# A change to a kernel

A Trainium2 kernel in raw Bass. Each change is traced through the code before it is run; then its result is given, and at the end why.

## The inputs

From the reference program:

~~~python
D_MODEL = 1024
BATCH = 1
SEQ = 128
DEPTH = 2
DEC_BATCH = 1
DEC_SEQ = 512
PAST_LEN = 128
GRID_W = 64
H_A = 4
D_A = 64
H_B = 4
D_B = 128
CONV_K = 5
CHUNK = 64
H_C = 4
D_C = 128
WIN_R = 8
WIN_C = 16
N_EXPERTS = 16
D_EXPERT = 1024
EC_FACTOR = 2
Q_BLOCK = 128
ROPE_BASE = 10000.0
EPS = 1e-6
NEG = -1e30
W_A = H_A * 2 * D_A
W_B = H_B * D_B
W_C = H_C * D_C
SPLIT_SIZES = (W_A, W_A, W_A,
               W_B, W_B, W_B, W_B,
               2 * H_B, 2 * H_B,
               W_C, W_C, W_C,
               D_MODEL, D_MODEL, D_MODEL)
D_IN = 3 * W_A + 4 * W_B + 4 * H_B + 3 * W_C + 3 * D_MODEL
kernel_name = 'hybrid_diffusion_prefix_trunk_step'
_drawn_inputs = setup_inputs
def setup_inputs(seed: int = 0) -> dict:
    key = jax.random.key(seed)
    keys = iter(jax.random.split(key, 40))
    def nrm(shape, scale):
        return jax.random.normal(next(keys), shape, jnp.float32) * scale
    D = D_MODEL
    dt = jnp.exp(jax.random.uniform(next(keys), (DEPTH, 2, H_B), jnp.float32, math.log(1e-3), math.log(1e-1)))
    return {
        'x_prompt': nrm((BATCH, SEQ, D), 1.0),
        'x_sample': nrm((DEC_BATCH, DEC_SEQ, D), 1.0),
        'c': nrm((DEC_BATCH, D), 1.0),
        'cache_diff_k': nrm((DEC_BATCH, DEPTH, PAST_LEN, H_A, 2 * D_A), 1.0),
        'cache_diff_v': nrm((DEC_BATCH, DEPTH, PAST_LEN, H_A, 2 * D_A), 1.0),
        'cache_na_k': nrm((DEC_BATCH, DEPTH, PAST_LEN, H_C, D_C), 1.0),
        'cache_na_v': nrm((DEC_BATCH, DEPTH, PAST_LEN, H_C, D_C), 1.0),
        'state_delta': nrm((DEC_BATCH, DEPTH, 2, H_B, D_B, D_B), 0.1),
        'c_ctx': nrm((D,), 1.0),
        'w_ada': nrm((DEPTH, D, 6 * D), 0.5 * D ** -0.5),
        'b_ada': nrm((DEPTH, 6 * D), 0.02),
        'g_norm1': 1.0 + nrm((DEPTH, D), 0.02),
        'g_norm2': 1.0 + nrm((DEPTH, D), 0.02),
        'w_in': nrm((DEPTH, D, D_IN), D ** -0.5),
        'conv_w': nrm((DEPTH, CONV_K, 3 * W_B), CONV_K ** -0.5),
        'a_log': jnp.log(jax.random.uniform(next(keys), (DEPTH, 2, H_B), jnp.float32, 1.0, 16.0)),
        'dt_bias': jnp.log(jnp.expm1(dt)),
        'g_onorm': 1.0 + nrm((DEPTH, D_B), 0.02),
        'lam_qk': nrm((DEPTH, 4, D_A), 0.1),
        'g_subln': 1.0 + nrm((DEPTH, 2 * D_A), 0.02),
        'rpb': nrm((DEPTH, H_C, 2 * WIN_R - 1, 2 * WIN_C - 1), 0.1),
        'w_br_a': nrm((DEPTH, W_A, D), W_A ** -0.5),
        'w_br_b': nrm((DEPTH, W_B, D), W_B ** -0.5),
        'w_br_c': nrm((DEPTH, W_C, D), W_C ** -0.5),
        'w_out': nrm((DEPTH, D, D), D ** -0.5),
        'w_router': nrm((DEPTH, D, N_EXPERTS), D ** -0.5),
        'w_e_gate': nrm((DEPTH, N_EXPERTS, D, D_EXPERT), D ** -0.5),
        'w_e_up': nrm((DEPTH, N_EXPERTS, D, D_EXPERT), D ** -0.5),
        'w_e_down': nrm((DEPTH, N_EXPERTS, D_EXPERT, D), D_EXPERT ** -0.5),
        'g_final': 1.0 + nrm((D,), 0.02),
    }
def setup_inputs(seed=0):
    import zlib
    import numpy as np
    out = dict(_drawn_inputs(seed))
    spreads = {}
    factors = {'cache_na_k': 3.719,
     'cache_na_v': 3.182,
     'state_delta': 3.342,
     'g_norm2': 6.615,
     'g_onorm': 8.0,
     'g_subln': 8.0,
     'rpb': 64.0,
     'g_final': 8.555}
    for name, (base, spread) in spreads.items():
        noise = np.random.default_rng([zlib.crc32(name.encode()), seed]).standard_normal(out[name].shape)
        drawn = base * np.exp(spread * noise) if base else spread * noise
        out[name] = __import__('jax').numpy.asarray(drawn.astype(out[name].dtype))
    for name, factor in factors.items():
        out[name] = (out[name] * factor).astype(out[name].dtype)
    return out
~~~

## The kernel

This version passes the check below. Parts that the changes do not touch are left out, as marked.

~~~python
import math
from contextlib import ExitStack
import numpy as np
import concourse.bass as bass
from concourse import mybir
F32 = mybir.dt.float32
ALU = mybir.AluOpType
ACT = mybir.ActivationFunctionType
AX = mybir.AxisListType.X
P = 128
D = 1024
KD = D // P
DEPTH = 2
TS, TP = 512, 128
T = TS + TP
NT = T // P
NTS = TS // P
H = 4
BR = H * P
NE, DE = 16, 1024
SLS = 2 * TS // NE
SLP = 2 * TP // NE
SL = SLS + SLP
NPAIR = NE // 2
SLOTP = 32
NPT = NE * SLOTP // P
GRID_W = 64
GROWS = TS // GRID_W
WIN_R, WIN_C = 8, 16
CONV = 5
EPS = 1e-6
NEG = -1e30
RING = 3
PADW = T + 8
SEG = dict(qa=0, ka=512, va=1024, qb=1536, kb=2048, vb=2560, zb=3072, ab=3584,
           qc=3600, kc=4112, vc=4624, ga=5136, gb=6160, gc=7184)
V_BADA, V_G1, V_G2, V_CONV, V_GO, V_GS = 0, 48, 56, 64, 124, 125
V_ROWS = 126
UNITS_OF = dict(ada=1, fm=5, tm=5, br=5)
FILL = []
# ... lines 41 to 47 left out
SPILLED = [_f for _f in FILL if _f[0] not in ("ada", "fold")]
PLAN = [("ada", a) for a in range(4)] + [("qb", 0), ("kb", 0), ("vb", 0), ("zb", 0)]
PLAN += [_f for _f in FILL if _f[0] != "fold"]
PLAN += [("br" + b, i) for b in "abc" for i in (0, 1)] + [("wo", 0), ("wo", 1)]
def kind_of(name):
    return "ada" if name == "ada" else "tm" if name in ("va", "vc") else "br" if name.startswith("br") else "fm"
CHUNK_AT, UNIT_AT = {}, {}
# ... lines 55 to 58 left out
PRE_CHUNKS, PRE_UNITS = len(PLAN), _u
LAYER_UNITS = PRE_UNITS
MOE = []
# ... lines 62 to 68 left out
MOE_AT = {_m: _q for _q, _m in enumerate(MOE)}
NMOE = len(MOE)
LAYER_CHUNKS = PRE_CHUNKS + NMOE
FIRST_UNITS = KD + 2
SIDE_SLOTS = [(_e, _w) for _e in range(NE + 1) for _w in "dmu" if (_e < NE if _w == "u" else _e)]
PASSES = [range(0, 4), range(4, 6), range(6, 8)]
SIDE_WORK = []
# ... lines 76 to 85 left out
SIDE = [_s for _s in SIDE]
SIDE_NO = {_w: _i for _i, (_s, _w) in enumerate(SIDE)}
NGATHER = 3 * KD
XADDS = 10 + len(PASSES) * KD + 2
def side_at(slot):
    return [w for s, w in SIDE if s == slot]
def side_before(e):
    return sum(1 for s, w in SIDE if s != "rest" and s[0] < e)
assert PRE_CHUNKS % RING == 0 and NMOE % RING == 0
def moe_no(l, e, part):
    return l * NMOE + MOE_AT[e, part]
def unit_no(l, name, i=0, j=0):
    return FIRST_UNITS + l * LAYER_UNITS + UNIT_AT[name, i] + j
def chunk_no(l, name, i=0):
    return l * LAYER_CHUNKS + CHUNK_AT[name, i]
def chunk_used(c):
    l, q = c // LAYER_CHUNKS, c % LAYER_CHUNKS
    if q < PRE_CHUNKS:
        name, i = PLAN[q]
        return "unit_computed", unit_no(l, name, i) + UNITS_OF[kind_of(name)]
    return "moe_computed", l * NMOE + q - PRE_CHUNKS + 1
CST = {}
# ... lines 108 to 112 left out
CSTW = _at
def constants():
    c = np.zeros((P, CSTW), np.float32)
    def put(name, a):
        o, w = CST[name]
        c[:, o:o + w] = a.reshape(P, w)
# ... lines 119 to 144 left out
NSTAGE = 9
STAGED = [len(range(_d, 5 * len(SPILLED), NSTAGE)) for _d in range(NSTAGE)]
STEPS = (6, 3, 2, 2, 2, 2, 2, 2, 3, 2, 3, 2, 2, 2, 2, 4)
GAPS = {("l2", _j): 5 for _j in range(8)}
# ... lines 149 to 151 left out
def fill_units():
    units = []
    for name, i in FILL:
        if name == "ada":
            units.append((name, i, 0, 2))
        elif name == "fold":
            units.append((name, i, 0, 1))
        else:
            units += [(name, i, j, 8) for j in range(5)]
    return units
# ... lines 162 to 167 left out
        for _ in range(n):
# ... lines 169 to 177 left out
DRAINS = drains()
def stage_no(name, i, j):
    return 5 * SPILLED.index((name, i)) + j
GROUPS = [(0, 0), (1, 3), (0, 1), (1, 2), (0, 2), (1, 1), (0, 3), (1, 0), (0, 4), (1, 4)]
NG = len(GROUPS)
ADDS = [g in ((0, 2), (1, 1), (0, 3), (1, 0), (1, 4)) for g in GROUPS]
AUNITS = [(-1, NTS)] + [(h, qt) for h in range(H) for qt in range(NTS)]
NA = len(AUNITS)
NPV = 1 + H
class Signals(dict):
    def __init__(self, nc, ctx):
        super().__init__()
        self.nc, self.ctx = nc, ctx
    def __missing__(self, name):
        self[name] = self.ctx.enter_context(self.nc.semaphore(name))
        return self[name]
class Chain:
    def __init__(self, eng, sem):
        self.eng, self.sem, self.n = eng, sem, 0
    def mark(self, ins):
        ins.then_inc(self.sem, 1)
        self.n += 1
    def wait(self):
        self.eng.wait_ge(self.sem, self.n)
    def link(self, ins):
        self.mark(ins)
        self.wait()
def build(nc, A, O):
    with ExitStack() as ctx:
        sig = Signals(nc, ctx)
        def sb(name, words):
            return ctx.enter_context(nc.sbuf_tensor(name, [P, words], F32))
# ... lines 210 to 214 left out
        vcol = sb("vcol", V_ROWS)
        vrow = sb("vrow", P)
# ... lines 217 to 227 left out
        def C(name):
            o, w = CST[name]
            return cst[:, o:o + w]
        ident = C("ident")
        def at(off, shape):
            n = int(np.prod(shape))
            v = arena[:, off:off + n]
            if len(shape) == 2:
                v = v.rearrange("p (a b) -> p a b", a=shape[0])
            if len(shape) == 3:
                v = v.rearrange("p (a b c) -> p a b c", a=shape[0], b=shape[1])
            return v
# ... lines 240 to 246 left out
        NS = 23880
# ... lines 248 to 254 left out
        Q = [at(7680, (H, T)), xflat[:, 0:H * T].rearrange("p (h t) -> p h t", h=H)]
        K = [at(10240, (H, T)), xflat[:, H * T:2 * H * T].rearrange("p (h t) -> p h t", h=H)]
# ... lines 257 to 271 left out
        XES, XEP = at(0, (NE, KD, SLS)), at(8192, (NE, KD, SLOTP))
# ... lines 273 to 282 left out
        YP = [at(13824, (D,))] + [at(8192 + D * g, (D,)) for g in range(NPT - 1)]
        Ysc = [at(14848, (D,))] + [at(D * j, (D,)) for j in range(NPAIR - 1)]
        ST = hT[:, 0:7, :].rearrange("p k t -> p (k t)")[:, 0:NPAIR * TS].rearrange("p (j t) -> p j t", j=NPAIR)
        STP = hT[:, 7, 0:NPT * TP].rearrange("p (j t) -> p j t", j=NPT)
# ... lines 287 to 289 left out
        ps = [ctx.enter_context(nc.psum_tensor(f"unit{i}", [P, 512], F32)) for i in range(2)]
        W = [ctx.enter_context(nc.psum_tensor(f"work{i}", [P, 512], F32)) for i in range(6)]
        scr = nc.dram_tensor("rpb_scratch", [DEPTH, H * (2 * WIN_R - 1), GRID_W * (2 * GRID_W - 1)], F32).ap()
        spill = nc.dram_tensor("spill", [DEPTH, len(SPILLED), P, H * T], F32).ap()
        xspill = nc.dram_tensor("x_spill", [DEPTH, P, KD * T], F32).ap()
        RPW = 2 * GRID_W - 1
        rpt = vrow[0:H * (2 * WIN_R - 1), 0:RPW]
        def h4(ap):
            return ap[:, :].rearrange("p (h c) -> p h c", h=H)
        def tile_t(t):
            return slice(t * P, (t + 1) * P)
        GRP = ((0, slice(0, TS)), (1, slice(TS, T)))
# ... lines 302 to 316 left out
            def slot_free(c):
                if c >= RING:
                    name, value = chunk_used(c - RING)
                    sp.wait_ge(sig[name], value)
            def load(c, src, words=4096, n=512):
                slot_free(c)
                sp.dma_start(ring[:, c % RING, 0:words].rearrange("p (k n) -> p k n", n=n), src)\
                    .then_inc(sig[f"chunk{c % RING}_loaded"], 16)
            for l in range(DEPTH):
                win = A["w_in"][l].rearrange("(k p) n -> p k n", p=P)
                def load_plan(q):
                    name, i = PLAN[q]
                    c = chunk_no(l, name, i)
                    if name == "ada":
                        load(c, A["w_ada"][l].rearrange("(k p) n -> p k n", p=P)[:, :, 512 * i:512 * i + 512])
                    elif name == "wo":
                        load(c, A["w_out"][l].rearrange("(k p) n -> p k n", p=P)[:, :, 512 * i:512 * i + 512])
                    elif name.startswith("br"):
                        load(c, A["w_br_" + name[2]][l].rearrange("(k p) n -> p k n", p=P)[:, :, 512 * i:512 * i + 512],
                             2048)
                    else:
                        load(c, win[:, :, SEG[name] + 512 * i:SEG[name] + 512 * i + 512])
# ... lines 339 to 355 left out
                def spilled(name, i=0):
                    last = stage_no(name, i, 4)
                    for d in range(NSTAGE):
                        n = (last - d + NSTAGE) // NSTAGE
                        sp.wait_ge(sig[f"stage{d}_stored"], 16 * (l * STAGED[d] + n))
                def back(dst, name, i, done):
                    sp.dma_start(dst, spill[l, SPILLED.index((name, i))]).then_inc(sig[done], 16)
                def flat(x):
                    return x.rearrange("p a b -> p (a b)")
# ... lines 365 to 409 left out
        def _(pool):
            pool.dma_start(cst[:, :], A["consts"]).then_inc(sig["consts_loaded"], 16)
            for i, n in enumerate(("c", "c_ctx", "g_final")):
                src = A[n][0] if n == "c" else A[n]
                pool.dma_start(crow[8 * i:8 * i + 8, :], src.rearrange("(k p) -> k p", p=P))\
                    .then_inc(sig["cond_loaded"], 16)
            for l in range(DEPTH):
                if l:
                    pool.wait_ge(sig["x_added"], l * XADDS)
                rows = [(V_BADA, 48, A["b_ada"][l].rearrange("(m p) -> m p", p=P)),
                        (V_G1, 8, A["g_norm1"][l].rearrange("(m p) -> m p", p=P)),
                        (V_G2, 8, A["g_norm2"][l].rearrange("(m p) -> m p", p=P)),
                        (V_GO, 1, A["g_onorm"][l:l + 1, :]), (V_GS, 1, A["g_subln"][l:l + 1, :])]
                for r, n, src in rows:
                    pool.dma_start(vrow[r:r + n, :], src).then_inc(sig["vectors_loaded"], 16)
                for j in range(CONV):
                    pool.dma_start(vrow[V_CONV + 12 * j:V_CONV + 12 * j + 12, :],
                                   A["conv_w"][l, j].rearrange("(c p) -> c p", p=P)).then_inc(sig["vectors_loaded"], 16)
                pool.dma_start(al, A["a_log"][l].rearrange("d h -> (d h)").partition_broadcast(P))\
                    .then_inc(sig["small_loaded"], 16)
                pool.dma_start(dtb, A["dt_bias"][l].rearrange("d h -> (d h)").partition_broadcast(P))\
                    .then_inc(sig["small_loaded"], 16)
                pool.dma_start(lq, A["lam_qk"][l].rearrange("a d -> (a d)").partition_broadcast(P))\
                    .then_inc(sig["small_loaded"], 16)
                pool.dma_start(wab, A["w_in"][l].rearrange("(k p) n -> p k n", p=P)[:, :, SEG["ab"]:SEG["ab"] + 16])\
                    .then_inc(sig["small_loaded"], 16)
                pool.dma_start(wrt, A["w_router"][l].rearrange("(k p) n -> p k n", p=P)).then_inc(sig["small_loaded"], 16)
                for d in range(2):
                    pool.dma_start(state[d], A["state_delta"][0, l, d].rearrange("h k v -> k h v"))\
                        .then_inc(sig["state_loaded"], 16)
                pool.wait_ge(sig["qk_squared"], 2 * H * (l + 1))
                pool.wait_ge(sig["vectors_turned"], l + 1)
                pool.memset(rpt, 0.0).then_inc(sig["rpb_cleared"], 1)
                pool.wait_ge(sig["rpb_cleared"], l + 1)
                pool.dma_start(rpt[:, GRID_W - WIN_C:GRID_W + WIN_C - 1], A["rpb"][l].rearrange("h a b -> (h a) b"))\
                    .then_inc(sig["rpb_loaded"], 16)
                pool.wait_ge(sig["rpb_loaded"], 16 * (l + 1))
                pool.dma_start(scr[l].rearrange("r (c x) -> r c x", c=GRID_W),
                               rpt.unsqueeze(1).to_broadcast([H * (2 * WIN_R - 1), GRID_W, RPW]))\
                    .then_inc(sig["rpb_padded"], 16)
                pool.wait_ge(sig["delta_turned"], H * (l + 1))
                pool.wait_ge(sig["state_stored"], 32 * (l + 1))
                for i, (kk, vv) in enumerate((("cache_diff_k", "cache_diff_v"), ("cache_na_k", "cache_na_v"))):
                    pool.dma_start(ctok[i], A[kk][0, l]).then_inc(sig["cache_loaded"], 16)
                    pool.dma_start(cval[i], A[vv][0, l]).then_inc(sig["cache_loaded"], 16)
                pool.wait_ge(sig["rpb_padded"], 16 * (l + 1))
                for h in range(H):
                    b = bmt[h % 2]
                    if h == 1:
                        pool.wait_ge(sig["pv_computed"], NPV * (2 * l + 1))
                    if h >= 2:
                        pool.wait_ge(sig["bias_used"], NTS * (l * H + h - 1))
                    off = (l * H + h) * (2 * WIN_R - 1) * GRID_W * RPW + GRID_W - 1
                    src = bass.AP(scr.tensor, off, [[RPW - 1, GRID_W], [GRID_W * RPW, 2 * WIN_R - 1], [1, GRID_W]])
                    for rr in range(2):
                        pool.dma_start(b[rr * GRID_W:(rr + 1) * GRID_W, rr:rr + 2 * WIN_R - 1, :], src)\
                            .then_inc(sig[f"bias{h % 2}_loaded"], 16)
                    pool.wait_ge(sig[f"bias{h % 2}_loaded"], 32 * (l * H // 2 + h // 2 + 1))
                    b3 = b[:, 1:2 * WIN_R - 1, :]
                    pool.tensor_tensor(b3, b3, C("negm").unsqueeze(1).to_broadcast([P, 2 * WIN_R - 2, GRID_W]), ALU.add)\
                        .then_inc(sig["bias_ready"], 1)
        @block.tensor
        def _(pe):
# ... lines 473 to 475 left out
            def begin(n):
                if n >= 2:
                    pe.wait_ge(sig["unit_emptied"], n - 1)
                return ps[n % 2]
            def chunk_in(c):
                pe.wait_ge(sig[f"chunk{c % RING}_loaded"], 16 * (c // RING + 1))
                return ring[:, c % RING, :].rearrange("p (k n) -> p k n", n=512)
            def used(ins):
                ins.then_inc(sig["unit_computed"], 1)
            def project(l, name, i, src, kk=KD, wait=None):
# ... lines 486 to 488 left out
                for m in range(4):
                    for k in range(kk):
                        if wait and m == 0:
                            pe.wait_ge(*wait(k))
                        last = mm(bank[:, tile_t(m)], w[:, k, m * P:(m + 1) * P], src[:, k, TS:T],
                                  start=k == 0, stop=k == kk - 1)
                used(last)
                for m in range(4):
# ... lines 497 to 500 left out
                    used(last)
            def ada(l, a):
                w = chunk_in(chunk_no(l, "ada", a))
                big = begin(unit_no(l, "ada", a))
                cond = ccol[:, 0:16].rearrange("p (g k) -> p k g", g=2)
                for r in range(2):
                    for q in range(4):
                        last = mm(big[32 * q:32 * q + 2, :], cond[:, 2 * q + r, :], w[:, 2 * q + r, :],
                                  start=r == 0, stop=r == 1)
                    if r == 1:
                        used(last)
                    yield
            def fold(l, a):
                pe.wait_ge(sig["unit_emptied"], unit_no(l, "ada", a, 1))
                if l or a:
                    pe.wait_ge(sig["mod_ready"], 12 * l + a)
                for m in range(4):
                    last = mm(W[5][:, 2 * m:2 * m + 2], adarow[a >= 4][:, tile_t(m)], C("fold"), start=True, stop=True)
                last.then_inc(sig["ada_folded"], 1)
                yield
            def fill_rows(l, name, i):
                w = chunk_in(chunk_no(l, name, i))
                bank = begin(unit_no(l, name, i))
                for m in range(4):
                    for k in range(KD):
                        last = mm(bank[:, tile_t(m)], w[:, k, m * P:(m + 1) * P], hT[:, k, TS:T],
                                  start=k == 0, stop=k == KD - 1)
                        if m == 3 and k == KD - 1:
                            used(last)
                        if k % 4 == 3:
                            yield
                for m in range(4):
                    bank = begin(unit_no(l, name, i, 1 + m))
                    for k in range(KD):
                        last = mm(bank[:, :], w[:, k, m * P:(m + 1) * P], hT[:, k, 0:TS],
                                  start=k == 0, stop=k == KD - 1)
                        if k == KD - 1:
                            used(last)
                        yield
            def fill_tokens(l, name, i):
                w = chunk_in(chunk_no(l, name, i))
                for t in range(NT):
                    big = begin(unit_no(l, name, i, t))
                    for k in range(KD):
                        last = mm(big[:, :], hT[:, k, tile_t(t)], w[:, k, :], start=k == 0, stop=k == KD - 1)
                        if k == KD - 1:
                            used(last)
                        yield
            def filler(l):
                for name, i in FILL:
                    if name == "ada":
                        yield from ada(l, i)
                    elif name == "fold":
                        yield from fold(l, i)
                    elif kind_of(name) == "tm":
                        yield from fill_tokens(l, name, i)
                    else:
                        yield from fill_rows(l, name, i)
            def norm_sum(n, k):
                pe.wait_ge(sig["squared"], n * KD + k + 1)
                mm(W[0][:, :], ones[:, :], sqb[:, k % 2, 0:TS], start=k == 0, stop=k == KD - 1)
                mm(W[1][:, 0:TP], ones[:, :], sqb[:, k % 2, TS:T], start=k == 0, stop=k == KD - 1)\
                    .then_inc(sig["square_summed"], 1)
            pe.wait_ge(sig["consts_loaded"], 16)
            pe.wait_ge(sig["x_loaded"], 32)
            for k in range(KD):
                big = begin(k)
                for t in range(NTS):
                    last = tr(big[:, tile_t(t)], xtok[:, t, tile_t(k)], ident)
                used(last)
            for half in range(2):
                big = begin(KD + half)
                for k in range(4):
                    last = tr(big[:, tile_t(k)], xtok[:, NTS, tile_t(4 * half + k)], ident)
                used(last)
            pe.wait_ge(sig["cond_silu"], 1)
            pe.wait_ge(sig["cond_loaded"], 48)
            tr(W[0][:, 0:24], crow[0:24, :], ident[0:24, 0:24]).then_inc(sig["cond_turned"], 1)
            pe.wait_ge(sig["cond_ready"], 1)
            for l in range(DEPTH):
                pe.wait_ge(sig["vectors_loaded"], 160 * (l + 1))
                tr(W[2][:, 0:V_ROWS], vrow[0:V_ROWS, :], ident[0:V_ROWS, 0:V_ROWS]).then_inc(sig["vectors_turned"], 1)
                for a in range(4):
                    for _ in ada(l, a):
                        pass
                    if a:
                        for _ in fold(l, a - 1):
                            pass
                for _ in fold(l, 3):
                    pass
                if l == 0:
                    for k in range(KD):
                        norm_sum(0, k)
                for i, s in enumerate(("qb", "kb", "vb", "zb")):
                    project(l, s, 0, hT, wait=(lambda k: (sig["h_ready"], 2 * l * KD + k + 1)) if i == 0 else None)
                fills = filler(l)
                def fill(gap):
                    for _ in range(GAPS[gap]):
                        next(fills, None)
# ... lines 600 to 733 left out
                for h in range(H):
                    if h:
                        pe.wait_ge(sig["delta_turned"], H * l + h)
                    for t in range(NTS):
                        tr(W[0][:, tile_t(t)], otok[:, t, tile_t(h)], ident)
                    tr(W[1][:, 0:TP], otok[:, NTS, tile_t(h)], ident).then_inc(sig["o_turned"], 1)
                    fill(("o", h))
                for _ in fills:
# ... lines 742 to 856 left out
                for k in range(KD):
                    pe.wait_ge(sig["h_ready"], (2 * l + 1) * KD + k + 1)
                    mm(W[2][0:NE, :], wrt[:, k, :], hT[:, k, 0:TS], start=k == 0, stop=k == KD - 1)
                    last = mm(W[3][0:NE, 0:TP], wrt[:, k, :], hT[:, k, TS:T], start=k == 0, stop=k == KD - 1)
                last.then_inc(sig["logits_rowed"], 1)
                pe.wait_ge(sig["logits_copied"], l + 1)
                for t in range(NT):
# ... lines 864 to 866 left out
                for t in range(NTS):
                    tr(W[3][0:NE, tile_t(t)], aff[:, t, :], ident)
                tr(W[4][0:NE, 0:TP], aff[:, NTS, :], ident).then_inc(sig["aff_turned"], 1)
                for t in range(NT):
                    for half in range(2):
# ... lines 872 to 882 left out
                def spread(j):
                    n, e, cols = (SLS, 2 * j, slice(0, TS)) if j < NPAIR else (SLOTP, 4 * (j - NPAIR), slice(TS, T))
                    for bank, src in ((W[0], posm), (W[1], affK)):
                        for c in range(P // n):
                            last = mm(bank[n * c:n * c + n, 0:cols.stop - cols.start],
                                      ident[0:NE, e + c:e + c + 1].to_broadcast([NE, n]), src[0:NE, cols],
                                      start=True, stop=True)
                    last.then_inc(sig["spread_computed"], 1)
# ... lines 891 to 905 left out
                pe.wait_ge(sig["gathered"], NGATHER * l + 2 * KD)
                def scatter(bank, part, k):
                    for j in PASSES[part]:
                        last = mm(bank[:, :], Ysc[j][:, tile_t(k)], ST[:, j, :],
                                  start=j == PASSES[part][0], stop=j == PASSES[part][-1])
                    last.then_inc(sig["scatter_computed"], 1)
# ... lines 912 to 929 left out
                def side_free(n):
                    if n:
                        kind = SIDE[n - 1][1][0]
                        done = sum(1 for s, w in SIDE[:n] if w[0] == kind)
                        if kind == "scatter":
                            pe.wait_ge(sig["x_added"], XADDS * l + 10 + done)
                        elif kind == "spread":
                            pe.wait_ge(sig["spread_ready"], (NPAIR + NPT) * l + done)
                        else:
                            pe.wait_ge(sig["gathered"], NGATHER * l + 2 * KD + done)
# ... lines 940 to 970 left out
                def turn_hidden(e):
                    pe.wait_ge(sig["hid_ready"], l * NE + e + 1)
                    if l * NE + e:
                        pe.wait_ge(sig["hidT_ready"], l * NE + e)
                    side_free(side_before(e + 1))
                    for m in range(4):
                        tr(W[0][:, tile_t(m)], hid[:, tile_t(m)], ident)
                    for m in range(2):
                        last = tr(W[1][:, tile_t(m)], hidp[:, tile_t(m)], ident)
                    last.then_inc(sig["hid_turned"], 1)
                for e in range(NE + 1):
# ... lines 982 to 994 left out
                        side_work((e, "u"))
                        expert_chunk(e, "u1")
                side_work("rest")
                side_free(len(SIDE))
                pe.wait_ge(sig["left_copied"], NE * (l + 1))
                pe.wait_ge(sig["right_copied"], NE * (l + 1))
                for half in range(2):
                    for k in range(4):
                        for g in range(NPT):
                            last = mm(W[3 + half][:, tile_t(k)], YP[g][:, tile_t(4 * half + k)], STP[:, g, :],
                                      start=g == 0, stop=g == NPT - 1)
                    last.then_inc(sig["scatter_computed"], 1)
                for k in range(KD):
                    if k >= 2:
                        pe.wait_ge(sig["x_added"], XADDS * (l + 1) - KD + k - 1)
                    scatter(W[2 + 3 * (k % 2)], 2, k)
                    if k:
                        norm_sum(2 * l + 2, k - 1)
                norm_sum(2 * l + 2, KD - 1)
            pe.wait_ge(sig["h_scaled"], (2 * DEPTH + 1) * KD)
            for t in range(NT):
                for half in range(2):
                    n = 2 * t + half
                    if n >= 2:
                        pe.wait_ge(sig["y_copied"], n - 1)
                    for k in range(4):
                        last = tr(W[2 + half][:, tile_t(k)], hT[:, 4 * half + k, tile_t(t)], ident)
                    last.then_inc(sig["y_turned"], 1)
        @block.scalar
        def _(act):
# ... lines 1025 to 1030 left out
            def unit(n):
                act.wait_ge(sig["unit_computed"], n + 1)
                return ps[n % 2]
            def emptied(ins):
                ins.then_inc(sig["unit_emptied"], 1)
            def copy_context(n, dst, f=ACT.Copy):
                emptied(a_(dst, h4(unit(n)), f))
            def copy_unit(n, dst, f=ACT.Copy):
                emptied(a_(dst, unit(n)[:, :], f))
            def ada(l, a):
                n = unit_no(l, "ada", a)
                big = unit(n)
                emptied(a_(adarow[a >= 4], big[:, :], ACT.Copy))
            def fold(l, a):
                act.wait_ge(sig["ada_folded"], 12 * l + a + 1)
                a_(mod[:, 4 * a:4 * a + 4, :], W[5][:, 0:8].rearrange("p (m g) -> p m g", g=2), ACT.Copy)\
                    .then_inc(sig["mod_ready"], 1)
            def square(n, k):
                if k >= 2:
                    act.wait_ge(sig["square_summed"], n * KD + k - 1)
                a_(sqb[:, k % 2, :], xT[:, k, :], ACT.Square).then_inc(sig["squared"], 1)
            def root(n):
                act.wait_ge(sig["square_summed"], (n + 1) * KD)
                act.wait_ge(sig["consts_loaded"], 16)
                a_(rt[:, 0, 0:TS], W[0][:, :], ACT.Sqrt, bias=eps, scale=1.0 / D)
                a_(rt[:, 0, TS:T], W[1][:, 0:TP], ACT.Sqrt, bias=eps, scale=1.0 / D).then_inc(sig["rooted"], 1)
            def norm(l):
                for k in range(KD):
                    if l:
                        act.wait_ge(sig["x_added"], XADDS * l - KD + k + 1)
                    elif k == 0:
                        act.wait_ge(sig["unit_emptied"], FIRST_UNITS)
                    square(2 * l, k)
                root(2 * l)
            def shift(n, base):
                for k in range(KD):
                    act.wait_ge(sig["h_scaled"], n * KD + k + 1)
                    for g, cols in GRP:
                        last = a_(hT[:, k, cols], hT[:, k, cols], ACT.Identity, bias=mod[:, base + k, g:g + 1])
                    last.then_inc(sig["h_ready"], 1)
            act.wait_ge(sig["cond_loaded"], 48)
            a_(crow[0:16, :], crow[0:16, :], ACT.Silu).then_inc(sig["cond_silu"], 1)
            for k in range(KD):
                copy_unit(k, xT[:, k, 0:TS])
            for half in range(2):
                copy_context(KD + half, xT[:, 4 * half:4 * half + 4, TS:T])
            for l in range(DEPTH):
                for a in range(4):
                    ada(l, a)
                    fold(l, a)
                if l == 0:
                    norm(0)
                shift(2 * l, 0)
                def drain(gap):
                    for name, i, j in DRAINS[gap]:
                        if name == "fold":
                            fold(l, i)
                            continue
                        if name == "ada":
                            act.wait_ge(sig["x_moved"], 16 * (2 * l + 1))
                            ada(l, i)
                            continue
                        n = stage_no(name, i, j)
                        if n < NSTAGE:
                            act.wait_ge(sig["x_moved"], 16 * (2 * l + 1))
                        else:
                            act.wait_ge(sig[f"stage{n % NSTAGE}_stored"], 16 * (l * STAGED[n % NSTAGE] + n // NSTAGE))
                        copy_unit(unit_no(l, name, i, j), stage[n % NSTAGE])
                def conv_silu(m):
                    act.wait_ge(sig["conv_done"], 12 * l + m + 1)
                    i, h = m // H, m % H
                    a_(cT[i][:, h, 0:TS], cvt[:, m % 2, 0:TS], ACT.Silu)
                    a_(cT[i][:, h, TS:T], cvt[:, m % 2, TS + 4:T + 4], ACT.Silu).then_inc(sig["conv_silu"], 1)
# ... lines 1104 to 1234 left out
                    def copy_probs(i):
                        h, qt = AUNITS[i]
                        act.wait_ge(sig["probs_turned"], NA * nb + i + 1)
                        if h < 0:
                            a_(aT[:, NTS, :], ps[0][:, :], ACT.Copy).then_inc(sig["probs_copied"], 1)
                            return
                        if qt == 0:
                            act.wait_ge(sig["pv_computed"], NPV * nb + 1 + h)
                        a_(aT[:, 0:NTS, tile_t(qt)], h4(ps[0]), ACT.Copy).then_inc(sig["probs_copied"], 1)
                        if qt == NTS - 1:
                            act.wait_ge(sig["ctx_turned"], H * nb + h + 1)
                            a_(aT[:, NTS, :], ps[1][:, :], ACT.Copy).then_inc(sig["ctx_copied"], 1)
                    def copy_out(h):
                        act.wait_ge(sig["pv_computed"], NPV * nb + h + 2)
                        out = oaT if br == 0 else ocT
                        if h < 0:
                            a_(out[:, :, TS:T], h4(ps[1]), ACT.Copy).then_inc(sig["attn_out"], 1)
                        else:
                            a_(out[:, h, 0:TS], ps[1][:, :], ACT.Copy).then_inc(sig["attn_out"], 1)
# ... lines 1254 to 1293 left out
                def gate_units(name, i, j, half, v, gbase):
                    n = unit_no(l, name, i, j)
                    if half:
                        act.wait_ge(sig["x_added"], v)
                    bank = unit(n)
                    for k in range(4):
# ... lines 1300 to 1302 left out
                    for k in range(4):
                        emptied(a_(xtmp[:, k % 2, :], unit(n + 1 + k)[:, :], ACT.Copy,
                                   scale=mod[:, gbase + 4 * half + k, 0:1]))
                        act.wait_ge(sig["x_added"], v + 2 + k)
                        square(2 * l + 1, 4 * half + k)
                for half in range(2):
# ... lines 1309 to 1311 left out
                a_(stat[:, 95:96], eps, ACT.Exp)
                act.wait_ge(sig["logits_rowed"], l + 1)
                a_(affT[0:NE, 0:TS], W[2][0:NE, :], ACT.Copy)
                a_(affT[0:NE, TS:T], W[3][0:NE, 0:TP], ACT.Copy).then_inc(sig["logits_copied"], 1)
# ... lines 1316 to 1322 left out
                def keep_sample(n, bank, part, k):
                    act.wait_ge(sig["gather_computed"], n + 1)
                    a_(XES[:, 8 * part:8 * part + 8, k, :], bank[:, :].rearrange("p (e s) -> p e s", e=8), ACT.Copy)\
                        .then_inc(sig["gathered"], 1)
# ... lines 1327 to 1334 left out
                def side_copy(slot):
                    for name, part, k in side_at(slot):
                        if name == "gather":
                            keep_sample(NGATHER * l + 2 * KD + k, W[1], 1, k)
                        if name == "spread":
                            act.wait_ge(sig["spread_computed"], (NPAIR + NPT) * l + k + 1)
                            dst, w = (ST[:, k, :], TS) if k < NPAIR else (STP[:, k - NPAIR, :], TP)
                            a_(dst, W[1][:, 0:w], ACT.Copy).then_inc(sig["spread_copied"], 1)
                def gate_hidden(e):
                    act.wait_ge(sig["moe_computed"], moe_no(l, e, "g1") + 1)
                    if l * NE + e:
                        act.wait_ge(sig["hid_turned"], l * NE + e)
                    a_(hid, ps[0][:, :], ACT.Silu)
                    a_(hidp, W[3][:, 0:256], ACT.Silu).then_inc(sig["hid_gated"], 1)
                def copy_turned(e):
                    act.wait_ge(sig["hid_turned"], l * NE + e + 1)
                    a_(hidT, W[0][:, :].rearrange("p (m h s) -> p m h s", m=4, h=2), ACT.Copy)
                    a_(hidTp, W[1][:, 0:256].rearrange("p (m q s) -> p m q s", m=2, q=4), ACT.Copy)\
                        .then_inc(sig["hidT_ready"], 1)
                def copy_left(e):
                    act.wait_ge(sig["moe_computed"], moe_no(l, e, "d1") + 1)
                    r, rp = SLS * (e % 2), SLOTP * (e % 4)
                    a_(Ysc[e // 2][r:r + SLS, 0:512], W[2][0:SLS, :], ACT.Copy)
                    for c in range(2):
                        last = a_(YP[e // 4][rp:rp + SLOTP, 256 * c:256 * c + 256],
                                  W[5][SLOTP * c:SLOTP * c + SLOTP, 0:256], ACT.Copy)
                    last.then_inc(sig["left_copied"], 1)
# ... lines 1362 to 1384 left out
            act.wait_ge(sig["y1_stored"], 16 * (NT // 2))
            act.wait_ge(sig["new_k_stored"], 32 * DEPTH)
            act.wait_ge(sig["new_v_stored"], 32 * DEPTH)
            act.wait_ge(sig["state_stored"], 32 * DEPTH)
            act.wait_ge(sig["rpb_padded"], 16 * DEPTH)
        @block.vector
        def _(dve):
            v_ = nc.vector
            ch = Chain(dve, sig["vec_chain"])
            TT, TSC, STT = v_.tensor_tensor, v_.tensor_scalar, v_.scalar_tensor_tensor
            def cols4(x, w=P):
                return x.unsqueeze(2).to_broadcast([P, H, w])
            def heads(m):
                return m.unsqueeze(1).to_broadcast([P, H, P])
            def norm_scale(n, col):
                dve.wait_ge(sig["rooted"], n + 1)
                ch.link(v_.reciprocal(rt[:, 0, :], rt[:, 0, :]))
                for k in range(KD):
                    for g, cols in GRP:
                        last = STT(hT[:, k, cols], xT[:, k, cols], col(k, g), rt[:, 0, cols], ALU.mult, ALU.mult)
                    last.then_inc(sig["h_scaled"], 1)
            v_.memset(ones[:, :], 1.0)
            dve.wait_ge(sig["cond_turned"], 1)
            v_.tensor_copy(ccol[:, :], W[0][:, 0:24]).then_inc(sig["cond_ready"], 1)
            dve.wait_ge(sig["consts_loaded"], 16)
            for l in range(DEPTH):
                lam0 = 0.8 - 0.6 * math.exp(-0.3 * l)
                dve.wait_ge(sig["vectors_turned"], l + 1)
                ch.link(v_.tensor_copy(vcol[:, :], W[2][:, 0:V_ROWS]))
                dve.wait_ge(sig["mod_ready"], 12 * l + 4)
                ch.link(TT(mod[:, 0:16, :], mod[:, 0:16, :],
                           vcol[:, 0:16].unsqueeze(2).to_broadcast([P, 16, 2]), ALU.add))
                ch.link(STT(amod[:, 0], mod[:, 8:16, :], 1.0, vcol[:, V_G1:V_G1 + 8].unsqueeze(2).to_broadcast([P, KD, 2]),
                            ALU.add, ALU.mult))
                norm_scale(2 * l, lambda k, g: amod[:, 0, k, g:g + 1])
# ... lines 1420 to 1426 left out
                for i, s in enumerate(("qb", "kb", "vb")):
                    for h in range(H):
# ... lines 1429 to 1432 left out
                        src, dst = pre[:, (i % 2) * H + h, :], cvt[:, m % 2, :]
                        taps = [vcol[:, V_CONV + 12 * j + m:V_CONV + 12 * j + m + 1] for j in range(CONV)]
                        ch.link(TSC(dst, src[:, 0:T + 4], taps[0], None, ALU.mult))
                        for j in range(1, CONV):
# ... lines 1437 to 1464 left out
                for i, (d, t) in enumerate(GROUPS):
# ... lines 1466 to 1510 left out
                    dve.wait_ge(sig["s0_ready"], n + 1)
                    v_.tensor_copy(mx[0][:, 0:1], ident[:, 0:1]).then_inc(sig["s_ready"], 1)
                    for s in range(3):
                        dve.wait_ge(sig["tct_computed"], 3 * n + s + 1)
# ... lines 1515 to 1667 left out
                        def merge(dst, gate, prod):
                            if b == 0:
                                TT(dst, gate, prod, ALU.mult).then_inc(sig["merged_ready"], 1)
                            else:
                                ch.link(TT(prod, gate, prod, ALU.mult))
                                TT(dst, dst, prod, ALU.add).then_inc(sig["merged_ready"], 1)
# ... lines 1674 to 1680 left out
                def add_x(n, half):
                    dve.wait_ge(sig["unit_emptied"], n + 1)
                    x = xT[:, 4 * half:4 * half + 4, :]
                    TT(x[:, :, TS:T], x[:, :, TS:T], xtmpp, ALU.add).then_inc(sig["x_added"], 1)
                    for k in range(4):
                        dve.wait_ge(sig["unit_emptied"], n + 2 + k)
                        TT(x[:, k, 0:TS], x[:, k, 0:TS], xtmp[:, k % 2, :], ALU.add).then_inc(sig["x_added"], 1)
                dve.wait_ge(sig["x_moved"], 16 * (2 * l + 2))
                for half in range(2):
                    add_x(unit_no(l, "wo", half), half)
                dve.wait_ge(sig["mod2_ready"], l + 1)
                dve.wait_ge(sig["x_added"], XADDS * l + 10)
                norm_scale(2 * l + 1, lambda k, g: amod[:, 1, k, g:g + 1])
                ch.mark(v_.memset(onesr[0:NE, :], 1.0))
# ... lines 1695 to 1717 left out
                def one_hot(dst, t, e0, n, w):
                    return TT(dst.rearrange("p (e s) -> p e s", e=n), C("iota")[:, 0:w].unsqueeze(1).to_broadcast([P, n, w]),
                              post[:, t, e0:e0 + n].unsqueeze(2).to_broadcast([P, n, w]), ALU.is_equal)
# ... lines 1721 to 1726 left out
                def gate_up(e):
                    dve.wait_ge(sig["moe_computed"], moe_no(l, e, "u1") + 1)
                    dve.wait_ge(sig["hid_gated"], l * NE + e + 1)
                    TT(hid, ps[1][:, :], hid, ALU.mult)
                    TT(hidp, W[4][:, 0:256], hidp, ALU.mult).then_inc(sig["hid_ready"], 1)
                def copy_right(e):
                    dve.wait_ge(sig["moe_computed"], moe_no(l, e, "d1") + 1)
                    r, rp = SLS * (e % 2), SLOTP * (e % 4)
                    v_.tensor_copy(Ysc[e // 2][r:r + SLS, 512:1024], W[2][SLS:2 * SLS, :])
                    for c in range(2, 4):
                        last = v_.tensor_copy(YP[e // 4][rp:rp + SLOTP, 256 * c:256 * c + 256],
                                              W[5][SLOTP * c:SLOTP * c + SLOTP, 0:256])
                    last.then_inc(sig["right_copied"], 1)
                def add_scattered(n, bank, k):
                    dve.wait_ge(sig["scatter_computed"], (XADDS - 10) * l + n + 1)
                    if n >= KD:
                        dve.wait_ge(sig["x_added"], XADDS * l + 10 + (n - KD if n < 2 * KD else KD + k) + 1)
                    x = xT[:, k, 0:TS]
                    STT(x, bank[:, :], mod[:, 40 + k, 0:1], x, ALU.mult, ALU.add).then_inc(sig["x_added"], 1)
                def side_add(slot):
                    for name, part, k in side_at(slot):
                        if name == "scatter":
                            add_scattered(KD * part + k, W[1], k)
                        if name == "spread":
                            dve.wait_ge(sig["spread_copied"], (NPAIR + NPT) * l + k + 1)
                            if k < NPAIR:
                                last = STT(ST[:, k, :], W[0][:, :], C("pm64"), ST[:, k, :], ALU.is_equal, ALU.mult)
                            else:
                                last = STT(STP[:, k - NPAIR, :], W[0][:, 0:TP], C("pm32"), STP[:, k - NPAIR, :],
                                           ALU.is_equal, ALU.mult)
                            last.then_inc(sig["spread_ready"], 1)
# ... lines 1758 to 1760 left out
                        copy_right(e - 1)
                        side_add((e, "m"))
                    if e < NE:
                        side_add((e, "u"))
                        gate_up(e)
                side_add("rest")
                for half in range(2):
                    dve.wait_ge(sig["scatter_computed"], (XADDS - 10) * l + 2 * KD + half + 1)
                    for k in range(4):
                        x = xT[:, 4 * half + k, TS:T]
                        last = STT(x, W[3 + half][:, tile_t(k)], mod[:, 40 + 4 * half + k, 1:2], x, ALU.mult, ALU.add)
                    last.then_inc(sig["x_added"], 1)
                for k in range(KD):
                    add_scattered(2 * KD + 2 + k, W[2 + 3 * (k % 2)], k)
                dve.wait_ge(sig["x_added"], XADDS * (l + 1))
            norm_scale(2 * DEPTH, lambda k, g: ccol[:, 16 + k:17 + k])
_OUTS = [("y_prompt", (1, TP, D)), ("y_sample", (1, TS, D)), ("new_diff_k", (1, DEPTH, TP, H, P)),
         ("new_diff_v", (1, DEPTH, TP, H, P)), ("new_na_k", (1, DEPTH, TP, H, P)),
         ("new_na_v", (1, DEPTH, TP, H, P)), ("new_state_delta", (1, DEPTH, 2, H, P, P))]
def kernel(**inputs):
    import concourse.bacc as bacc
# ... lines 1782 to 1784 left out
    for name, a in list(inputs.items()) + [("consts", constants())]:
        a = np.ascontiguousarray(a)
        arrays[f"in_{name}"] = a
        A[name] = nc.dram_tensor(f"in_{name}", a.shape, F32, kind="ExternalInput").ap()
    for name, shape in _OUTS:
        O[name] = nc.dram_tensor(f"out_{name}", shape, F32, kind="ExternalOutput").ap()
# ... lines 1791 to 1794 left out
~~~

## The check

Each version is built for the chip and then run in the instruction-level simulator with its race detector on. The run must end, and the outputs must be finite and agree with the reference within bounds. A version can fail by a data race, a semaphore race, a deadlock, NaN or inf, wrong values, a read of memory that it has not written, or a refusal by the build. The simulator fills memory that was never written with NaN and refuses most reads of bytes that still belong to an earlier tile. The race detector takes semaphore waits and drains, with what follows from them, as order. Queue order serves between TensorE's matmuls and transposes, except in the row-tile case below; on another engine it does not order a compute instruction's write after an earlier compute instruction's read, whatever the distance. It also counts as data races, when nothing orders them, two engines on one PSUM bank and 32-partition quadrant, reads included; two matmuls from different row tiles of one tiling mode into one bank and quadrant; and two Pool instructions in which different Q7 cores both read or both write the same 16 partitions, the cores being counted from each operand's start partition. A wait on an engine's compute instruction covers its earlier compute instructions. Most reads of SBUF or PSUM bytes last written under another tensor's name are refused, padding included.

## Change 1, to the kernel above

~~~diff
--- before.py
+++ after.py
@@ -415,7 +415,7 @@
                     .then_inc(sig["cond_loaded"], 16)
             for l in range(DEPTH):
                 if l:
-                    pool.wait_ge(sig["x_added"], l * XADDS)
+                    pool.wait_ge(sig["logits_rowed"], l)
                 rows = [(V_BADA, 48, A["b_ada"][l].rearrange("(m p) -> m p", p=P)),
                         (V_G1, 8, A["g_norm1"][l].rearrange("(m p) -> m p", p=P)),
                         (V_G2, 8, A["g_norm2"][l].rearrange("(m p) -> m p", p=P)),
@@ -434,6 +434,8 @@
                 pool.dma_start(wab, A["w_in"][l].rearrange("(k p) n -> p k n", p=P)[:, :, SEG["ab"]:SEG["ab"] + 16])\
                     .then_inc(sig["small_loaded"], 16)
                 pool.dma_start(wrt, A["w_router"][l].rearrange("(k p) n -> p k n", p=P)).then_inc(sig["small_loaded"], 16)
+                if l:
+                    pool.wait_ge(sig["x_added"], l * XADDS)
                 for d in range(2):
                     pool.dma_start(state[d], A["state_delta"][0, l, d].rearrange("h k v -> k h v"))\
                         .then_inc(sig["state_loaded"], 16)
@@ -518,6 +520,16 @@
                     last = mm(W[5][:, 2 * m:2 * m + 2], adarow[a >= 4][:, tile_t(m)], C("fold"), start=True, stop=True)
                 last.then_inc(sig["ada_folded"], 1)
                 yield
+            def turn_vectors(l):
+                pe.wait_ge(sig["vectors_loaded"], 160 * (l + 1))
+                tr(W[0 if l else 2][:, 0:V_ROWS], vrow[0:V_ROWS, :], ident[0:V_ROWS, 0:V_ROWS])\
+                    .then_inc(sig["vectors_turned"], 1)
+            def modulate(l, a):
+                for _ in ada(l, a):
+                    pass
+                if a:
+                    for _ in fold(l, a - 1):
+                        pass
             def fill_rows(l, name, i):
                 w = chunk_in(chunk_no(l, name, i))
                 bank = begin(unit_no(l, name, i))
@@ -578,17 +590,12 @@
             tr(W[0][:, 0:24], crow[0:24, :], ident[0:24, 0:24]).then_inc(sig["cond_turned"], 1)
             pe.wait_ge(sig["cond_ready"], 1)
             for l in range(DEPTH):
-                pe.wait_ge(sig["vectors_loaded"], 160 * (l + 1))
-                tr(W[2][:, 0:V_ROWS], vrow[0:V_ROWS, :], ident[0:V_ROWS, 0:V_ROWS]).then_inc(sig["vectors_turned"], 1)
-                for a in range(4):
-                    for _ in ada(l, a):
+                if l == 0:
+                    turn_vectors(0)
+                    for a in range(4):
+                        modulate(0, a)
+                    for _ in fold(0, 3):
                         pass
-                    if a:
-                        for _ in fold(l, a - 1):
-                            pass
-                for _ in fold(l, 3):
-                    pass
-                if l == 0:
                     for k in range(KD):
                         norm_sum(0, k)
                 for i, s in enumerate(("qb", "kb", "vb", "zb")):
@@ -998,6 +1005,8 @@
                 side_free(len(SIDE))
                 pe.wait_ge(sig["left_copied"], NE * (l + 1))
                 pe.wait_ge(sig["right_copied"], NE * (l + 1))
+                if l + 1 < DEPTH:
+                    turn_vectors(l + 1)
                 for half in range(2):
                     for k in range(4):
                         for g in range(NPT):
@@ -1005,12 +1014,17 @@
                                       start=g == 0, stop=g == NPT - 1)
                     last.then_inc(sig["scatter_computed"], 1)
                 for k in range(KD):
-                    if k >= 2:
+                    if k >= 1:
                         pe.wait_ge(sig["x_added"], XADDS * (l + 1) - KD + k - 1)
-                    scatter(W[2 + 3 * (k % 2)], 2, k)
+                    scatter(W[2 + 2 * (k % 2)], 2, k)
                     if k:
                         norm_sum(2 * l + 2, k - 1)
+                    if k % 2 and l + 1 < DEPTH:
+                        modulate(l + 1, k // 2)
                 norm_sum(2 * l + 2, KD - 1)
+                if l + 1 < DEPTH:
+                    for _ in fold(l + 1, 3):
+                        pass
             pe.wait_ge(sig["h_scaled"], (2 * DEPTH + 1) * KD)
             for t in range(NT):
                 for half in range(2):
@@ -1061,7 +1075,15 @@
                     elif k == 0:
                         act.wait_ge(sig["unit_emptied"], FIRST_UNITS)
                     square(2 * l, k)
+                    if l and k % 2 and l < DEPTH:
+                        modulate(l, k // 2)
+                if l and l < DEPTH:
+                    fold(l, 3)
                 root(2 * l)
+            def modulate(l, a):
+                if a:
+                    fold(l, a - 1)
+                ada(l, a)
             def shift(n, base):
                 for k in range(KD):
                     act.wait_ge(sig["h_scaled"], n * KD + k + 1)
@@ -1075,10 +1097,10 @@
             for half in range(2):
                 copy_context(KD + half, xT[:, 4 * half:4 * half + 4, TS:T])
             for l in range(DEPTH):
-                for a in range(4):
-                    ada(l, a)
-                    fold(l, a)
                 if l == 0:
+                    for a in range(4):
+                        modulate(0, a)
+                    fold(0, 3)
                     norm(0)
                 shift(2 * l, 0)
                 def drain(gap):
@@ -1403,14 +1425,17 @@
                     for g, cols in GRP:
                         last = STT(hT[:, k, cols], xT[:, k, cols], col(k, g), rt[:, 0, cols], ALU.mult, ALU.mult)
                     last.then_inc(sig["h_scaled"], 1)
+            def keep_vectors(l):
+                dve.wait_ge(sig["vectors_turned"], l + 1)
+                ch.link(v_.tensor_copy(vcol[:, :], W[0 if l else 2][:, 0:V_ROWS]))
             v_.memset(ones[:, :], 1.0)
             dve.wait_ge(sig["cond_turned"], 1)
             v_.tensor_copy(ccol[:, :], W[0][:, 0:24]).then_inc(sig["cond_ready"], 1)
             dve.wait_ge(sig["consts_loaded"], 16)
             for l in range(DEPTH):
                 lam0 = 0.8 - 0.6 * math.exp(-0.3 * l)
-                dve.wait_ge(sig["vectors_turned"], l + 1)
-                ch.link(v_.tensor_copy(vcol[:, :], W[2][:, 0:V_ROWS]))
+                if l == 0:
+                    keep_vectors(0)
                 dve.wait_ge(sig["mod_ready"], 12 * l + 4)
                 ch.link(TT(mod[:, 0:16, :], mod[:, 0:16, :],
                            vcol[:, 0:16].unsqueeze(2).to_broadcast([P, 16, 2]), ALU.add))
@@ -1764,6 +1789,8 @@
                         side_add((e, "u"))
                         gate_up(e)
                 side_add("rest")
+                if l + 1 < DEPTH:
+                    keep_vectors(l + 1)
                 for half in range(2):
                     dve.wait_ge(sig["scatter_computed"], (XADDS - 10) * l + 2 * KD + half + 1)
                     for k in range(4):
@@ -1771,7 +1798,7 @@
                         last = STT(x, W[3 + half][:, tile_t(k)], mod[:, 40 + 4 * half + k, 1:2], x, ALU.mult, ALU.add)
                     last.then_inc(sig["x_added"], 1)
                 for k in range(KD):
-                    add_scattered(2 * KD + 2 + k, W[2 + 3 * (k % 2)], k)
+                    add_scattered(2 * KD + 2 + k, W[2 + 2 * (k % 2)], k)
                 dve.wait_ge(sig["x_added"], XADDS * (l + 1))
             norm_scale(2 * DEPTH, lambda k, g: ccol[:, 16 + k:17 + k])
 _OUTS = [("y_prompt", (1, TP, D)), ("y_sample", (1, TS, D)), ("new_diff_k", (1, DEPTH, TP, H, P)),
~~~

### Trace

1. Hunks in order.
- Pool: the layer-1 `vrow`, `al`, `dtb`, `lq`, `wab` and `wrt` loads now wait for `logits_rowed` >= l. The `x_added` wait moves down to the `state` loads.
- PE: new `turn_vectors` (W[0] when l is 1, else W[2]) and `modulate`. The layer head runs them only for l == 0.
- PE layer end: `turn_vectors(l+1)` comes before the context scatter. Sample scatters move from W[2]/W[5] to W[2]/W[4], waiting from k >= 1. `modulate(l+1, k // 2)` follows at odd k, and `fold(l+1, 3)` last.
- ACT: `norm(l)` holds `modulate` at odd k and `fold(l, 3)` before `root`. The layer head keeps only layer 0.
- DVE: `keep_vectors` copies `vcol`, for layer 1 after `side_add("rest")`. `add_scattered` reads W[2]/W[4].

2. Do the early Pool loads overwrite live data? For `vrow`, layer 0's transpose was waited for by `vectors_turned`. The `rpt` source of the scratch DMA lies in `vrow`, and Pool passed `rpb_padded` >= 16 before the bias loads. `wrt` is read by the logits matmuls, the last of which raises `logits_rowed`; matmuls complete in program order, as the Trainium skill's TensorE page says. The small vectors serve attention and delta work, upstream of `h_ready` and so of `logits_rowed`. The placement of `al`, `lq` and `wab` is left out, so an alias with a MoE buffer cannot be tested.

3. Counts: five rows plus five conv DMAs give 160, so `turn_vectors(1)` waits for 320. Pool reaches these DMAs without needing the end of layer 0, and its `x_added` >= 36 wait comes after them. No cycle through Pool.

4. W[0] at `turn_vectors(1)`. Earlier readers are `copy_turned` on ACT and the spread comparison on DVE. `left_copied` >= 16 follows the last `copy_turned` on ACT. Each side item waits for its predecessor, and `side_free(len(SIDE))` waits for the last. `right_copied` covers DVE up to expert 15. The bank is free.

5. `keep_vectors(1)` waits for `vectors_turned` >= 2. Could PE be waiting for DVE there? Its waits are for `side_add` and `copy_right`, both earlier on DVE. The next write of W[0] is `norm_sum(2, 0)`, needing `squared` >= 17. ACT squares after `x_added` >= 29, an increment later than the vector copy on DVE. That closes the bank.

6. Is `vcol` overwritten early? DVE passed `x_added` >= 10 in this layer, covering its own earlier reads of the normal uses. That matters because its queue does not order a write after a read. The MoE part printed does not read `vcol`; the b_ada uses for `mod` precede `mod2_ready`. Earlier ACT uses, if any, are covered by `hid_gated`.

7. Scatter banks. XADDS = 10 + 24 + 2 = 36. After the sixteen side adds and two context adds the count is 28.
- k=0 uses W[2], freed by `left_copied` and `right_copied`.
- k=1 uses W[4], whose context half is read by the 28th add; the wait is 36 - 8 + 1 - 1 = 28. Exact.
- k=2 waits 29, the add that read W[2]; k=3 waits 30; k=7 waits 34, the add of k=5 from W[4].
DVE uses the same index expression. With `k >= 2` left in place k=1 would have raced; the changed condition closes it.

8. W[5] under the folds. `copy_left` and `copy_right` of expert 15 read it last, both waited for. Scatters no longer touch it. `fold(1, 0)` waits for `mod_ready` 12, and layer 0 has twelve folds. `fold(1, 1)` to `fold(1, 3)` wait for 13, 14 and 15, so ACT has read each result before the next write.

9. Unit banks. Expert 15 leaves `ps[0]` for ACT and `ps[1]` for DVE. `turn_hidden(15)` waits for `hid_ready`, raised by DVE after `hid_gated`, so both are read before `ada(1, 0)`. `begin(n)` asks for `unit_emptied` >= n-1, and unit numbers keep their order. The full-bank copy takes finite stale rows from earlier full writes under the same name, as before.

10. Can PE and ACT block each other?
- k=1: PE needs `squared` 17, sums slice 0, runs ada0. ACT squares slices 0 and 1, then empties ada0.
- k=2: ACT needs `square_summed` 17, already given.
- k=3: PE needs slice 2 squared, runs ada1, then `fold(1, 0)` with ada0 emptied. ACT needs slice 1 summed (PE's k=2), takes `ada_folded` 13, then empties ada1.
- k=5 repeats with ada2 and fold1.
- k=7: PE sums slice 6, runs ada3 and fold2. ACT squares slice 7, copies fold2 and empties ada3. PE then sums slice 7 and runs fold3; ACT takes `ada_folded` 16 and roots.
No wait points backwards. `add_scattered` itself waits only for `scatter_computed` and `x_added`, not directly for these ACT steps.

11. `adarow[0]`: ACT runs `fold(a-1)` before `ada(a)`, so `ada_folded` precedes each overwrite; `unit_emptied` precedes each PE read. Does its memory overlap `Ysc`, `YP` or `ST`, still read by the scatters? Its declaration is left out, and this stays open. The two-way choice `adarow[a >= 4]` makes the question a real one.

12. `mod`: the new folds write columns 0 to 15, while the layer-0 scatters read 40 to 47. Disjoint. Layer 0's users of columns 0 to 15 finished before its `h_ready`. DVE still waits for `mod_ready` 16 before the bias addition, with `vcol` linked earlier.

13. Chunks: ada0 to ada2 need the last MoE chunks used. ada3 at k=7 needs `unit_computed` of ada0, given at k=1. The loader's order around the x spill is left out: an `x_added` 36 wait before ada3's load would hang, but no printed line has one. At the last layer, `l + 1 < DEPTH` and `l < DEPTH` both shut out layer 2.

14. Later W[0] to W[5] writes in layer 1 follow `h_ready`, hence `rooted`, `mod_ready` 16 and `x_added` 36. The closures are defined before their calls, and no operand changes engine or memory kind.

15. Forecast: a pass. The riskiest new access is the k=1 scatter into W[4], closed by `if k >= 1` with the wait for 28. Next is `turn_vectors(1)` into W[0], closed by the side waits and the later `x_added` chain. What remains is unseen placement of `adarow[0]` and the small vectors, and the loader's order.

Verdict before the run: it passes the check (chance of passing: 75 in 100).

### Result

The version passed the check. It also gave the right result on a Trainium2 chip.

## Why change 1 passed

A near version failed with a data race:

~~~text
PsumBankConflict: PSUM bank conflict (core 0): PE WRITE(work0) and the earlier DVE READ(work0) both use PSUM bank 2, partitions 0-31, and nothing orders them: the earlier instruction is DVE instruction #3 and engine PE is only synchronized with DVE instructions through #2.
Prior Instruction I-17557 : DVE TensorCopy wait:S[vectors_turned]>=1 out=[dt.float32@vcol_set:[[126, 128], [1, 126]]] in=[dt.float32@work0_set:[[512, 128], [1, 126]]]  update:S[vec_chain]++1
[cut]
~~~

From that version to this one:

~~~diff
--- before.py
+++ after.py
@@ -523,5 +523,6 @@
             def turn_vectors(l):
                 pe.wait_ge(sig["vectors_loaded"], 160 * (l + 1))
-                tr(W[0][:, 0:V_ROWS], vrow[0:V_ROWS, :], ident[0:V_ROWS, 0:V_ROWS]).then_inc(sig["vectors_turned"], 1)
+                tr(W[0 if l else 2][:, 0:V_ROWS], vrow[0:V_ROWS, :], ident[0:V_ROWS, 0:V_ROWS])\
+                    .then_inc(sig["vectors_turned"], 1)
             def modulate(l, a):
                 for _ in ada(l, a):
@@ -1427,5 +1428,5 @@
             def keep_vectors(l):
                 dve.wait_ge(sig["vectors_turned"], l + 1)
-                ch.link(v_.tensor_copy(vcol[:, :], W[0][:, 0:V_ROWS]))
+                ch.link(v_.tensor_copy(vcol[:, :], W[0 if l else 2][:, 0:V_ROWS]))
             v_.memset(ones[:, :], 1.0)
             dve.wait_ge(sig["cond_turned"], 1)
~~~

The place most likely to break is the bank that holds the turned vectors. In layer 0, `norm_sum(0, 0)` writes W[0] after waiting only for `squared` >= 1. That comes from ACT, whose `norm(0)` waits for `unit_emptied`, so nothing on this path waits for DVE's `vcol` copy.

`W[0 if l else 2]` keeps layer 0 in W[2], as the kernel before the change did. The near version used W[0] in both layers. Its message names PE's write of `work0` against DVE instruction #3, the copy into `vcol` waiting for `vectors_turned` >= 1. PE is synchronized only through #2, which in code order is the `ccol` copy raising `cond_ready`. The PE write is cut from the message; likely it is `norm_sum(0, 0)`.

In layer 1, W[0] is safe. `norm_sum(2, 0)` needs `squared` >= 17, ACT's square needs `x_added` >= 29, and DVE issues that add after `keep_vectors(1)`, whose `ch.link` waits for its copy.

The rule is in the message and in the Trainium skill's PSUM page: two engines on one bank and 32-partition quadrant need an order. A wait on a DVE instruction covers the earlier ones, as the check states.

The trace in hindsight. The forecast was right. Steps 5 and 7 decided it: W[0] is closed by 17 and 29, and W[4] by 28, which recounts as 10 + 16 + 2. One remark in step 13 is false: an `x_added` 36 wait before ada3's load alone would not hang. PE issues the k=7 scatter before `modulate(l + 1, 3)`, and DVE's add of k=7 brings the count to 36 without ada3. Such a wait would hang before the loads of ada0 to ada2, which PE needs at k=1, 3 and 5. The forecast did not rest on this remark.

There is a gap: step 1 records W[2] for layer 0, but no step asks why the bank differs there or tests layer 0's `norm_sum(0, 0)`, where the near version failed. Step 7's remark on keeping `k >= 2` was not run.

Steps 2, 11 and 13 rested on left-out lines. The pass settles for the simulator that neither the small vectors nor `adarow[0]` races with live data, and that the loader does not hang. The chip run gave the right result as well.

To carry over. When a transpose and its DVE copy move to another PSUM bank in a loop over layers, check in each layer separately that the bank's next PE writer waits, directly or through ACT, for something DVE signals after that copy.
